# A change to a kernel

A Trainium2 kernel in raw Bass. Each change is traced through the code before it is run; then its result is given, and at the end why.

## The inputs

From the reference program:

~~~python
D_MODEL = 1024
BATCH = 1
SEQ = 128
DEPTH = 2
DEC_BATCH = 1
DEC_SEQ = 256
PAST_LEN = 128
GRID_W = 64
EPS = 1e-6
SSD_HEADS = 16
SSD_HEAD_DIM = 64
D_INNER = SSD_HEADS * SSD_HEAD_DIM
SSD_GROUPS = 2
HEADS_PER_GROUP = SSD_HEADS // SSD_GROUPS
SSD_STATE = 128
SSD_CONV = 3
SSD_CHUNK = 128
CONV_CH = D_INNER + 2 * SSD_GROUPS * SSD_STATE
MLA_HEADS = 16
Q_LORA = 384
KV_LORA = 256
QK_NOPE = 64
ROPE_DIM = 32
V_DIM = 64
ROPE_THETA = 10000.0
Q_BLOCK = 128
ATTN_SCALE = (QK_NOPE + ROPE_DIM) ** -0.5
FFT_GROUPS = 4
FFT_GROUP_W = 256
FFT_W = FFT_GROUPS * FFT_GROUP_W
D_FF = 2816
FFN_CONV = 3
N_BRANCH = 3
OFF_XBC = D_INNER
OFF_DT = OFF_XBC + CONV_CH
OFF_QD = OFF_DT + 2 * SSD_HEADS
OFF_KVD = OFF_QD + Q_LORA
OFF_FFT = OFF_KVD + KV_LORA + ROPE_DIM
IN_COLS = OFF_FFT + FFT_W
kernel_name = "hybrid_ssd_mla_fnet_diffusion_step"
~~~

The reference program's inputs, by name, type and shape:

~~~text
x_prompt: float32 [1, 128, 1024]
x_sample: float32 [1, 256, 1024]
cache_ckv: float32 [1, 2, 128, 256]
cache_kpe: float32 [1, 2, 128, 32]
state_ssm: float32 [1, 2, 2, 16, 64, 128]
c: float32 [1, 1024]
c_ctx: float32 [1024]
w_ada: float32 [2, 1024, 6144]
b_ada: float32 [2, 6144]
g_pre_mix: float32 [2, 1024]
g_post_mix: float32 [2, 1024]
g_pre_ffn: float32 [2, 1024]
g_post_ffn: float32 [2, 1024]
w_in: float32 [2, 1024, 4288]
w_gate: float32 [2, 1024, 3072]
b_gate: float32 [2, 3072]
w_o: float32 [2, 1024, 1024]
conv_ssd_w: float32 [2, 3, 1536]
conv_ssd_b: float32 [2, 1536]
dt_bias: float32 [2, 2, 16]
a_log: float32 [2, 2, 16]
d_skip: float32 [2, 16]
g_ssd_norm: float32 [2, 1024]
w_ssd_out: float32 [2, 1024, 1024]
g_q_norm: float32 [2, 384]
w_q_up: float32 [2, 384, 1536]
g_kv_norm: float32 [2, 256]
w_kv_up: float32 [2, 256, 2048]
w_mla_out: float32 [2, 1024, 1024]
w_fft_out: float32 [2, 1024, 1024]
w_up: float32 [2, 1024, 5632]
conv_ffn_w: float32 [2, 3, 5632]
conv_ffn_b: float32 [2, 5632]
w_down: float32 [2, 2816, 1024]
~~~

## The kernel

This version passes the check below. Parts that the changes do not touch are left out, as marked.

~~~python
from contextlib import ExitStack
import numpy as np
import concourse.bass as bass
from concourse import mybir
F32 = mybir.dt.float32
F32R = mybir.dt.float32r
BF16 = mybir.dt.bfloat16
ALU = mybir.AluOpType
ACT = mybir.ActivationFunctionType
AX = mybir.AxisListType
P = 128
LAYERS = 2
CTX, LAT, PAST = 128, 256, 128
T = CTX + LAT
KEYS = T + PAST
D = 1024
DB = D // P
# ... lines 18 to 22 left out
QL, KVL = 384, 256
QB, KVB = QL // P, KVL // P
XBC_B = 12
FF_B = 22
FF_H = FF_B // 2
# ... lines 28 to 31 left out
SEGS = ((0, CTX), (CTX, T))
CHUNKS = T // P
PROB = 3 * LAT + CTX
RING = 4
AHEAD = 2
STAGES = {}
TILES = 0
# ... lines 39 to 41 left out
    STAGES[_name] = (TILES, _count)
# ... lines 43 to 57 left out
for _name, _count in (("ident", 128), ("tri", 256), ("ones", 128), ("rope", T), ("dft_ch", 2 * 512),
# ... lines 59 to 62 left out
N_DFT = N_CONSTS - N_KEPT
class Signal:
    def __init__(self, sem, per_layer):
# ... lines 66 to 72 stand in the diff
    ctx = ExitStack()
    with ctx:
        def sb(name, shape, dt=F32):
# ... lines 76 to 78 left out
        def signal(name, per_layer):
            return Signal(sem(name), per_layer)
# ... lines 81 to 89 left out
        coef = sb("coef", [P, 6, DB, 2])
        h_hi = sb("h_hi", [P, DB, T], F32R)
        h_lo = sb("h_lo", [P, DB, T], F32R)
        in_hi = sb("in_hi", [P, DB * T + KVB * KEYS + QB * T], F32R)
        in_lo = sb("in_lo", [P, DB * T + KVB * KEYS + QB * T], F32R)
        y_hi, y_lo = (v[:, 0:FF_H * T].rearrange("p (k n) -> p k n", k=FF_H) for v in (in_hi, in_lo))
        kvq_hi, kvq_lo = (v[:, DB * T:] for v in (in_hi, in_lo))
        wide = sb("wide", [P, DB, T])
        mix = sb("mix", [P, DB, T])
        root = sb("root", [P, T])
        rstd = sb("rstd", [P, T])
# ... lines 101 to 104 left out
        low = mix[:, 0:KVB + QB, :]
# ... lines 106 to 148 left out
        ps = ctx.enter_context(nc.psum_tensor("ps", [P, 8, 512], F32))
# ... lines 150 to 157 left out
        ones = const("ones")
# ... lines 159 to 165 left out
        q_hi = kvq_hi[:, KVB * KEYS:].rearrange("p (k n) -> p k n", k=QB)
        q_lo = kvq_lo[:, KVB * KEYS:].rearrange("p (k n) -> p k n", k=QB)
# ... lines 168 to 172 left out
        used = signal("used", TILES)
        taken = signal("taken", TILES)
# ... lines 175 to 181 stand in the diff
        side_used = signal("side_used", SIDE)
# ... lines 183 to 189 stand in the diff
        kvq_hi_made = signal("kvq_hi_made", 5)
        kvq_lo_made = signal("kvq_lo_made", 5)
        y_value = signal("y_value", 2 * DB)
        y_hi_made = signal("y_hi_made", 4 * DB + FF_B)
        y_lo_made = signal("y_lo_made", 4 * DB + FF_B)
# ... lines 195 to 243 left out
        ch_made = signal("ch_made", CHUNKS * GROUPS)
        ch_taken = signal("ch_taken", CHUNKS * GROUPS)
# ... lines 246 to 254 stand in the diff
        mixed = signal("mixed", 1 + 2 * DB)
        dve_chain = signal("dve_chain", DVE_LINKS)
        act_chain = signal("act_chain", ACT_LINKS)
        def through(eng, stage, body):
            t, count = STAGES[stage]
            first, end = t, t + count
            while t % RING and t < end:
                body(t, t // RING, t % RING, t - first)
                t += 1
            turns = (end - t) // RING
            if turns > 1:
                with eng.Fori(0, turns) as r:
                    for j in range(RING):
                        body(r * RING + (t + j), r + t // RING, j, r * RING + (t + j - first))
                t += turns * RING
            while t < end:
                body(t, t // RING, t % RING, t - first)
# ... lines 272 to 277 stand in the diff
            settle(dve, dve_marks)
            return dve.engine_nop()
        def spread(ap, n):
            return ap.unsqueeze(2).broadcast_to([ap.shape[0], ap.shape[1], n])
        def repeat(ap, n):
            return ap.unsqueeze(1).broadcast_to([ap.shape[0], n, ap.shape[1]])
        def ssd(pe, L):
            for c in range(CHUNKS):
# ... lines 286 to 288 left out
                if c == 1:
                    pe.wait_ge(rows_out.sem, rows_out.at(L, 5))
# ... lines 291 to 306 left out
            pe.matmul(ps[:, 3, 96:192], ones, dts[:, 1, :], start=True, stop=True).then_inc(acum_sums.sem, 1)
# ... lines 308 to 337 left out
            def rows(u):
                c, g, d = UNITS[u]
                if u >= 2:
                    pe.wait_ge(decay_ready.sem, decay_ready.at(L, u - 1))
                for h in range(HALF):
                    bank = ps[:, 4 + 2 * (u % 2) + h // 4, :]
                    if h % 4 == 0:
                        pe.matmul(bank, ident_bf[:, :], repeat(far_bf[:, d, :], 4), start=True, stop=False)
                    at = c * 32 + d * 16 + g * HALF + h
                    for i in range(3):
                        m = pe.matmul(bank[:, h % 4 * P:(h % 4 + 1) * P],
                                      dta_parts[:, i, at:at + 1].broadcast_to([P, P]), tri_bf[:, d, :],
                                      start=False, stop=(h % 4 == 3 and i == 2))
                m.then_inc(rows_made.sem, 1)
# ... lines 352 to 367 left out
        def attention(pe, L, half, product, weights, tile_in):
            t0 = STAGES[f"heads{half}"][0]
            for i in range(4):
# ... lines 371 to 377 left out
                m.then_inc(used.sem, 1)
            for i in range(2):
# ... lines 380 to 384 left out
                m.then_inc(used.sem, 1)
            for i in range(2):
                t = t0 + 6 + i
                tile_in(L, t)
                for s in range(KEYS // P):
                    cols = slice(s * P, (s + 1) * P)
                    parts = []
# ... lines 392 to 395 left out
                m.then_inc(used.sem, 1)
# ... lines 397 to 447 left out
        def fourier(pe, L):
# ... lines 449 to 459 left out
            for b in range(DB):
                g, w = b // 2, (b % 2) * P
                if b >= 4:
                    pe.wait_ge(y_lo_made.sem, y_lo_made.at(L, 2 * DB + b - 3))
# ... lines 464 to 474 left out
        def up_stage(eng, half, body):
            t, count = STAGES[f"up{half}"]
            first, end = t, t + count
# ... lines 478 to 505 left out
        def lagged(eng, first, count, body):
            for t in range(first, first + RING):
                body(t, t // RING, t % RING, t - first)
            sub_stage(eng, first + RING, count - RING, lambda t, turn, j, k: body(t, turn, j, k + RING))
# ... lines 510 to 513 left out
        def gates(L, act, refill, stage, branch):
            def body(t, turn, j, k, i, is_gate):
                refill(L, t, turn, j)
                if is_gate:
                    act.wait_ge(taken.sem, taken.at(L, t + AHEAD))
                    act.activation(gate[:, :], ps[:, 2 * (j % 2), 0:T], ACT.Sigmoid,
                                   bias=param_at("b_gate", i + branch * DB, 1, 0)).then_inc(gate_made.sem, 1)
            pairs(act, stage, body)
        def pairs(eng, stage, body):
            t, count = STAGES[stage]
            first, end = t, t + count
# ... lines 525 to 536 left out
        def ssd_act(L, act, link):
# ... lines 538 to 552 left out
            for u, (c, g, d) in enumerate(UNITS):
# ... lines 554 to 558 left out
                for h in range(HALF):
                    at = c * 32 + d * 16 + g * HALF + h
                    m = act.activation(decay[:, u % 2 * HALF + h, :],
                                       ps[:, 4 + 2 * (u % 2) + h // 4, h % 4 * P:(h % 4 + 1) * P], ACT.Exp,
                                       bias=dts[:, 3, at:at + 1])
                m.then_inc(decay_ready.sem, 1)
        def attention_act(L, act, refill, half):
# ... lines 566 to 589 left out
            def max_row(h):
                act.wait_ge(max_turned.sem, max_turned.at(L, base + h + 1))
                act.activation(q_t[96:97, h, :], ps[96:97, 6, 0:T], ACT.Copy, scale=-1.0).then_inc(max_in.sem, 1)
# ... lines 593 to 606 left out
        def o_hi(L, b):
            nc.scalar.wait_ge(o_ready.sem, o_ready.at(L, 2 * b + 2))
            nc.scalar.activation(y_hi[:, b, :], wide[:, b, :], ACT.Copy).then_inc(y_hi_made.sem, 1)
        def y_los(L, n, value):
            dve = nc.vector
            for k in range(DB):
                dve.wait_ge(y_hi_made.sem, y_hi_made.at(L, n * DB + k + 1))
                dve.tensor_tensor(y_lo[:, k, :], value(k), y_hi[:, k, :].bitcast(F32), ALU.subtract)\
                   .then_inc(y_lo_made.sem, 1)
        def merge(L, stage, branch):
            dve = nc.vector
            def body(t, turn, j, k, i, is_gate):
# ... lines 619 to 621 left out
                if is_gate:
                    dve.wait_ge(gate_made.sem, gate_made.at(L, i + branch * DB + 1))
                    after(dve).then_inc(taken.sem, 1)
                    return
                dve.wait_ge(used.sem, used.at(L, t + 1))
                bank = ps[:, 2 * (j % 2), 0:T]
                if branch == 0:
                    dve.tensor_tensor(mix[:, i, :], gate[:, :], bank, ALU.mult).then_inc(taken.sem, 1)
                else:
                    dve.wait_ge(mixed.sem, mixed.at(L, i + (1 + (branch - 1) * DB)))
                    dve.tensor_tensor(gated[:, :], gate[:, :], bank, ALU.mult).then_inc(taken.sem, 1)
                    dve.wait_ge(taken.sem, taken.at(L, t + 1 + AHEAD))
                    dve.tensor_tensor(mix[:, i, :], mix[:, i, :], gated[:, :], ALU.add).then_inc(mixed.sem, 1)
            pairs(dve, stage, body)
            if branch == 0:
                after(dve).then_inc(mixed.sem, 1)
        def ssd_dve(L, dve, link):
# ... lines 639 to 732 left out
            for u, (c, g, d) in enumerate(UNITS):
                dve.wait_ge(decay_ready.sem, decay_ready.at(L, u + 1))
                buf = decay[:, u % 2 * HALF:(u % 2 + 1) * HALF, :]
                dve.tensor_tensor(buf, buf, repeat(cb[:, 2 * c + g, :], HALF), ALU.mult).then_inc(weighted.sem, 1)
# ... lines 737 to 743 left out
        def attention_dve(L, dve, link, split, tick_taken, half):
            t0 = STAGES[f"heads{half}"][0]
            for i in range(4):
# ... lines 747 to 755 left out
                dve.tensor_tensor(q_t[64:96, 2 * i:2 * i + 2, :], ps[64:96, b:b + 2, 0:T], repeat(rope[64:96, :], 2),
                                  ALU.mult).then_inc(q_rot.sem, 1)
                dve.wait_ge(q_rot.sem, q_rot.at(L, n + 2))
                tick_taken()
                dve.tensor_tensor(q_t[64:96, 2 * i:2 * i + 2, :], q_t[64:96, 2 * i:2 * i + 2, :], rot[64:96, :, :],
                                  ALU.add).then_inc(q_rot.sem, 1)
# ... lines 762 to 773 left out
            def o_lo(b):
                dve.wait_ge(y_hi_made.sem, y_hi_made.at(L, DB + b + 1))
                dve.tensor_tensor(y_lo[:, b, :], wide[:, b, :], y_hi[:, b, :].bitcast(F32), ALU.subtract)\
                   .then_inc(y_lo_made.sem, 1)
# ... lines 778 to 783 left out
            def normalise(h):
                dve.wait_ge(o_made.sem, o_made.at(L, base + h + 1))
                bank = ps[:, 4 + h % 2, 0:T]
# ... lines 787 to 808 left out
        def _(sp):
# ... lines 810 to 820 left out
        def _(pool):
# ... lines 822 to 824 left out
            def side_load(L, g):
                if g == 4:
                    pool.wait_ge(h_lo_made.sem, h_lo_made.at(L, DB))
# ... lines 828 to 841 left out
            with pool.Fori(0, LAYERS) as L:
# ... lines 843 to 858 left out
                pool.dma_start(o_ckv[L], ckv[:, :, 0:CTX]).then_inc(stored, 16)
# ... lines 860 to 871 left out
                settle(pool, pool_marks)
                pool.memset(v_tok[:, :, :, 1, :], 1.0).then_inc(kpe_spread.sem, 1)
                pool.wait_ge(kpe_spread.sem, kpe_spread.at(L, 2))
                settle(pool, pool_marks)
                pool.tensor_copy(k_t[64:96, :, :], repeat(kpe[64:96, :], HALF)).then_inc(kpe_spread.sem, 1)
                pool.wait_ge(o_made.sem, o_made.at(L, HEADS))
                settle(pool, pool_marks)
# ... lines 879 to 885 stand in the diff
            for j in range(AHEAD):
                pool.wait_ge(arrived[j].sem, 16 * (LAYERS * TURNS + 1))
        @block.tensor
        def _(pe):
            def product(out, blocks, first=True, last=True):
                for i, (ah, al, bh, bl) in enumerate(blocks):
                    start, stop = first and i == 0, last and i == len(blocks) - 1
                    pe.matmul(out, ah, bh, start=start, stop=False)
                    pe.matmul(out, ah, bl, start=False, stop=False)
                    m = pe.matmul(out, al, bh, start=False, stop=stop)
                return m
            def weights(j, k, n=P, at=None):
                lo = k * P if at is None else at
                return w_hi[:, j % AHEAD, lo:lo + n], w_lo[:, j % AHEAD, lo:lo + n]
            def tile_in(L, t):
                pe.wait_ge(lo_made.sem, lo_made.at(L, t + 1))
# ... lines 902 to 924 stand in the diff
                pe.wait_ge(side_in[g % 2].sem, side_in[g % 2].at(L, SIDE_ARRIVED[g]))
                for i in range(SIDE_TILES):
                    if g in (4, 5):
                        tile = side_three[g][:, i * 1024:(i + 1) * 1024] if i < 3 else side_last
                    else:
                        tile = side_slot[g % 2][:, i, :]
                    for kk in range(DB):
                        m = pe.matmul(ps[0:8, 5 + g % 2, 0:P], cond_pad[:, kk, 6 - 2 * i:14 - 2 * i],
                                      tile[:, kk * P:(kk + 1) * P], start=(i == 0 and kk == 0),
                                      stop=(i == SIDE_TILES - 1 and kk == DB - 1))
                m.then_inc(side_used.sem, 1)
            def columns(L, v):
                pe.wait_ge(rows_out.sem, rows_out.at(L, 2 * v + 2))
                if v:
                    pe.wait_ge(cols_taken.sem, cols_taken.at(L, v))
                for p in range(2):
                    m = pe.matmul(ps[:, 4, 8 * p:8 * p + 8], mod_rows[:, p, :], ident[0:8, 0:8], start=True, stop=True)
                m.then_inc(cols_made.sem, 1)
            pe.wait_ge(loaded, 48)
            pe.wait_ge(cond_ready, 2)
            pe.wait_ge(side_used.sem, 2)
# ... lines 946 to 1002 stand in the diff
                        pe.wait_ge(y_lo_made.sem, y_lo_made.at(L, 4 * DB + half * FF_H + 1 + k))
                        for b in range(DB):
                            wh, wl = weights(j, b)
                            m = product(ps[:, b, 0:T], [(wh, wl, y_hi[:, k, :], y_lo[:, k, :])],
                                        first=(k == 0), last=(k == FF_H - 1))
                        m.then_inc(used.sem, 1)
                    t0 = STAGES[f"down{half}"][0]
                    for k in range(FF_H):
# ... lines 1011 to 1018 stand in the diff
            def link(L, ins):
                steps[0] += 1
                ins.then_inc(act_chain.sem, 1)
                act.wait_ge(act_chain.sem, act_chain.at(L, steps[0]))
            def refill(L, t, turn, j):
                act.wait_ge(used.sem, used.at(L, t + 1))
                nxt = (j + AHEAD) % RING
                act.wait_ge(arrived[nxt].sem, arrived[nxt].at(L, 16 * (turn + (j + AHEAD) // RING + 1)))
                act.activation(w_hi[:, j % AHEAD, :], raw[:, nxt, :], ACT.Copy).then_inc(hi_made.sem, 1)
            def idle(L, stage):
                through(act, stage, lambda t, turn, j, k: refill(L, t, turn, j))
            def rows(L, g):
                act.wait_ge(side_used.sem, side_used.at(L, g + 3))
# ... lines 1032 to 1043 stand in the diff
            act.activation(cond_pad[:, :, 6:8], cond[:, :, :], ACT.Silu).then_inc(cond_ready, 1)
            for t in range(AHEAD):
                act.wait_ge(arrived[t].sem, 16)
# ... lines 1047 to 1058 stand in the diff
                       .then_inc(conv_mid.sem, 1)
                def xbc_silu(j, k):
                    act.wait_ge(conv_done.sem, conv_done.at(L, k + 1))
                    act.activation(xbc[:, k, :], conv[:, j % 2, :], ACT.Silu).then_inc(silu_done.sem, 1)
                def proj(t, turn, j, k):
                    refill(L, t, turn, j)
                    if not (isinstance(k, int) and k < 2):
# ... lines 1066 to 1069 left out
                t0 = STAGES["proj"][0]
                lagged(act, t0, XBC_B, proj)
                for k in range(XBC_B, 18):
                    t = t0 + k
                    refill(L, t, t // RING, t % RING)
                    if k == XBC_B:
                        xbc_silu(k - 1, k - 1)
                        bank = ps[:, 2 * (t % 2), :]
# ... lines 1078 to 1089 stand in the diff
                ssd_act(L, act, link)
# ... lines 1091 to 1104 stand in the diff
                def f_tile(t, turn, j, k):
                    refill(L, t, turn, j)
                    act.activation(wide[:, k, :], ps[:, 2 * (j % 2), 0:T], ACT.Copy).then_inc(f_ready.sem, 1)
                through(act, "f", f_tile)
                for i in range(CHUNKS * GROUPS):
                    act.wait_ge(ch_made.sem, ch_made.at(L, i + 1))
                    act.activation(f_ch[:, i // GROUPS, i % GROUPS, :], ps[:, 4 + i % 4, :], ACT.Copy)\
                       .then_inc(ch_taken.sem, 1)
                for b in range(DB):
# ... lines 1114 to 1137 stand in the diff
                        if a:
                            act.wait_ge(conv_done.sem, conv_done.at(L, k + (XBC_B + base + 1)))
                            act.activation(gate[:, :], conv[:, j % 2, :], ACT.Silu).then_inc(silu_done.sem, 1)
                        else:
                            act.wait_ge(ag_value.sem, ag_value.at(L, i + (half * FF_H + 1)))
                            act.activation(y_hi[:, i, :], gated[:, :], ACT.Copy).then_inc(y_hi_made.sem, 1)
                    def up(t, turn, j, k, a, i, half=half, base=base):
                        refill(L, t, turn, j)
                        first = isinstance(k, int)
                        if a and not (first and k < 2):
                            act.wait_ge(silu_done.sem, silu_done.at(L, i + (XBC_B + DB + half * FF_H)))
                        if not a and not (first and k < 2):
                            act.wait_ge(ag_value.sem, ag_value.at(L, i + half * FF_H))
                        centre(L, j, "ffn_w", "ffn_b", k + base)
                        if not (first and k == 0):
# ... lines 1153 to 1168 stand in the diff
            steps = [0]
            def link(L, ins):
                steps[0] += 1
                ins.then_inc(dve_chain.sem, 1)
                dve.wait_ge(dve_chain.sem, dve_chain.at(L, steps[0]))
# ... lines 1174 to 1177 left out
            def lo_part(out, value, hi):
                return dve.tensor_tensor(out, value, hi.bitcast(F32), ALU.subtract)
            def tick_taken():
                after(dve).then_inc(taken.sem, 1)
# ... lines 1182 to 1196 stand in the diff
                out = coef[:, 3 * which + (1, 0, 2)[kind], :, :]
                m = dve.tensor_tensor(out if kind == 0 else mod[:, :, :],
                                      ps[:, 4, 0:16].rearrange("p (k s) -> p k s", s=2),
                                      spread(param("b_ada", v * DB, DB), 2), ALU.add)
                m.then_inc(cols_taken.sem, 1)
                dve.wait_ge(cols_taken.sem, cols_taken.at(L, v + 1))
                if kind == 1:
                    link(L, dve.scalar_tensor_tensor(
                        out=out, in0=mod[:, :, :], scalar=1.0,
                        in1=spread(param(("g_pre_mix", "g_pre_ffn")[which], 0, DB), 2), op0=ALU.add, op1=ALU.mult))
                elif kind == 2:
# ... lines 1208 to 1220 stand in the diff
                for lo, hi in SEGS:
                    m = dve.scalar_tensor_tensor(out=buf[:, lo + 1:hi], in0=bank[:, lo:hi - 1],
                                                 scalar=param_at(w_name, k, 3, 0), in1=buf[:, lo + 1:hi],
                                                 op0=ALU.mult, op1=ALU.add)
                m.then_inc(conv_left.sem, 1)
                dve.wait_ge(conv_left.sem, conv_left.at(L, n + 1))
                for lo, hi in SEGS:
                    m = dve.scalar_tensor_tensor(out=buf[:, lo:hi - 1], in0=bank[:, lo + 1:hi],
# ... lines 1229 to 1237 left out
            for d in range(2):
                dve.tensor_copy(tri_bf[:, d, :], tri[d])
                dve.tensor_scalar(far_bf[:, d, :], tri[d], 1.0, 1e30, ALU.subtract, ALU.mult)
# ... lines 1241 to 1244 left out
                   .then_inc(lo_made.sem, 1)
            for _ in range(AHEAD):
# ... lines 1247 to 1259 stand in the diff
                    taps(L, k, j, "conv_w", k, None)
                t0 = STAGES["proj"][0]
# ... lines 1262 to 1266 left out
                bank = ps[:, 2 * (j % 2), :]
                dve.tensor_tensor(gated[64:96, :], bank[32:64, 0:T], rope[32:64, :], ALU.mult).then_inc(kpe_ready.sem, 1)
                dve.tensor_tensor(kpe[64:96, 0:T], bank[64:96, 0:T], rope[64:96, :], ALU.mult).then_inc(kpe_ready.sem, 1)
                dve.wait_ge(kpe_ready.sem, kpe_ready.at(L, 2))
                tick_taken()
                dve.tensor_tensor(kpe[64:96, 0:T], kpe[64:96, 0:T], gated[64:96, :], ALU.add).then_inc(kpe_ready.sem, 1)
                for k in range(KVB + QB):
# ... lines 1274 to 1276 left out
                    dve.wait_ge(used.sem, used.at(L, t + 1))
                    dve.tensor_copy(low[:, k, :], ps[:, 2 * (j % 2), 0:T]).then_inc(taken.sem, 1)
# ... lines 1279 to 1282 left out
                after(dve).then_inc(ckv_ready.sem, 1)
                for k in range(KVB):
                    after(dve).then_inc(kvq_value.sem, 1)
# ... lines 1286 to 1289 left out
                for k in range(QB):
                    dve.scalar_tensor_tensor(out=low[:, KVB + k, :], in0=low[:, KVB + k, :], scalar=param("g_q", k),
                                             in1=rstd[:, :], op0=ALU.mult, op1=ALU.mult).then_inc(kvq_value.sem, 1)
                for k in range(QB):
                    dve.wait_ge(kvq_hi_made.sem, kvq_hi_made.at(L, KVB + k + 1))
                    lo_part(q_lo[:, k, :], low[:, KVB + k, :], q_hi[:, k, :]).then_inc(kvq_lo_made.sem, 1)
                ssd_dve(L, dve, link)
                def z_tile(t, turn, j, k):
                    split(L, t, turn, j)
                    dve.wait_ge(silu_done.sem, silu_done.at(L, XBC_B + k + 1))
                    dve.tensor_tensor(wide[:, k, :], wide[:, k, :], conv[:, j % 2, :], ALU.mult).then_inc(y_value.sem, 1)
# ... lines 1301 to 1303 left out
                for k in range(DB):
                    dve.scalar_tensor_tensor(out=wide[:, k, :], in0=wide[:, k, :], scalar=param("g_ssd", k),
                                             in1=rstd[:, :], op0=ALU.mult, op1=ALU.mult).then_inc(y_value.sem, 1)
# ... lines 1307 to 1312 left out
                through(dve, "f", lambda t, turn, j, k: (split(L, t, turn, j),
# ... lines 1314 to 1316 left out
                merge(L, "out_fft", 2)
                y_los(L, 3, lambda k: mix[:, k, :])
                through(dve, "w_o", lambda t, turn, j, k: (split(L, t, turn, j),
                                                          dve.wait_ge(wo_ready.sem, wo_ready.at(L, k + 1)),
# ... lines 1321 to 1331 stand in the diff
                        dve.wait_ge(y_hi_made.sem, y_hi_made.at(L, i + (4 * DB + half * FF_H + 1)))
                        lo_part(y_lo[:, i, :], gated[:, :], y_hi[:, i, :]).then_inc(y_lo_made.sem, 1)
                    def up(t, turn, j, k, a, i, half=half):
                        split(L, t, turn, j)
                        taps(L, k + (XBC_B + half * FF_B), j, "ffn_w", k + half * FF_B, None)
                        if a:
                            if not (isinstance(i, int) and i == 0):
                                ag_lo(i - 1)
                        else:
                            if not (isinstance(i, int) and i == 0):
                                dve.wait_ge(y_lo_made.sem, y_lo_made.at(L, i + (4 * DB + half * FF_H)))
                            dve.wait_ge(silu_done.sem, silu_done.at(L, i + (XBC_B + DB + half * FF_H + 1)))
                            dve.tensor_tensor(gated[:, :], gate[:, :], conv[:, j % 2, :], ALU.mult)\
# ... lines 1345 to 1366 stand in the diff
    i = np.arange(n)
    angle = 2 * np.pi * ((i[:, None] * i[None, :]) % n) / n
    return np.cos(angle) * scale, np.sin(angle) * scale
# ... lines 1370 to 1374 left out
def constant_tables():
    out = np.zeros((P, N_CONSTS), np.float32)
    def put(name, value):
        at, n = CONSTS[name]
# ... lines 1379 to 1395 left out
    _, sign = rope_swap()
# ... lines 1397 to 1402 left out
def pack_weights(w):
    tiles = np.zeros((LAYERS * TILES, P, 1024), np.float32)
    swap, _ = rope_swap()
# ... lines 1406 to 1413 left out
        def cols(matrix, at, n=P):
# ... lines 1415 to 1433 left out
        for half in range(2):
# ... lines 1435 to 1451 left out
def pack_params(w):
    out = np.zeros((LAYERS, P, N_PARAMS), np.float32)
    def put(name, value):
        at, n = PARAMS[name]
        out[:, :, at:at + n] = value.transpose(1, 0, 2)
    def columns(v):
        return v.reshape(LAYERS, -1, P).transpose(2, 0, 1)
# ... lines 1459 to 1507 left out
~~~

## The check

Each version is built for the chip and then run in the instruction-level simulator with its race detector on. The run must end, and the outputs must be finite and agree with the reference within bounds. A version can fail by a data race, a semaphore race, a deadlock, NaN or inf, wrong values, a read of memory that it has not written, or a refusal by the build. The simulator fills memory that was never written with NaN and refuses most reads of bytes that still belong to an earlier tile. The race detector takes semaphore waits and drains, with what follows from them, as order. Queue order serves between TensorE's matmuls and transposes, except in the row-tile case below; on another engine it does not order a compute instruction's write after an earlier compute instruction's read, whatever the distance. It also counts as data races, when nothing orders them, two engines on one PSUM bank and 32-partition quadrant, reads included; two matmuls from different row tiles of one tiling mode into one bank and quadrant; and two Pool instructions in which different Q7 cores both read or both write the same 16 partitions, the cores being counted from each operand's start partition. A wait on an engine's compute instruction covers its earlier compute instructions. Most reads of SBUF or PSUM bytes last written under another tensor's name are refused, padding included.

## Change 1, to the kernel above

~~~diff
--- before.py
+++ after.py
@@ -66,7 +66,9 @@
         self.sem, self.per_layer = sem, per_layer
     def at(self, layer, n):
         return layer * self.per_layer + n
-DVE_LINKS = 61
+NORM_BLOCKS = (DB, KVB, QB, DB, DB, DB, DB)
+DOWN_ORDER = (7, 0, 1, 2, 3, 4, 5, 6)
+DVE_LINKS = 57
 ACT_LINKS = 0
 def build_program(nc, a_x, a_cond, a_state, a_ckv, a_kpe, a_params, a_consts, a_weights, a_ada,
                   o_x, o_ckv, o_kpe, o_state):
@@ -175,7 +177,7 @@
         ready = sem("ready")
         cond_ready = sem("cond_ready")
         pool_marks, pe_marks, dve_marks = sem("pool_marks"), sem("pe_marks"), sem("dve_marks")
-        squares = signal("squares", 7)
+        squares = signal("squares", sum(NORM_BLOCKS))
         sums = signal("sums", 7)
         roots = signal("roots", 7)
         side_in = [Signal(sem(f"side_in{i}"), 112) for i in range(2)]
@@ -183,7 +185,10 @@
         rows_out = signal("rows_out", SIDE)
         cols_made = signal("cols_made", SIDE // 2)
         cols_taken = signal("cols_taken", SIDE // 2)
+        cols_used = signal("cols_used", 2)
+        scaled_by = signal("scaled_by", 4 * DB)
         h_value = signal("h_value", 2 * DB)
+        h_latent = signal("h_latent", 2 * DB)
         h_hi_made = signal("h_hi_made", 2 * DB)
         h_lo_made = signal("h_lo_made", 2 * DB)
         kvq_value = signal("kvq_value", 5)
@@ -246,9 +251,10 @@
         pos_made = signal("pos_made", DB)
         wo_ready = signal("wo_ready", DB)
         down_made = signal("down_made", 2)
-        down_taken = signal("down_taken", 2)
-        x_ready = signal("x_ready", 1)
-        x_mid = signal("x_mid", 1)
+        down_taken = signal("down_taken", 1 + DB)
+        down_taken_act = signal("down_taken_act", 1)
+        x_ready = signal("x_ready", DB)
+        x_mid = signal("x_mid", DB)
         dt_abs = signal("dt_abs", 1)
         dt_exp = signal("dt_exp", 2)
         to_end = signal("to_end", 1)
@@ -272,6 +278,10 @@
                 t += 1
         def at_tile(slot, name="raw"):
             return raw[:, slot % RING, :]
+        def anew(eng, L):
+            return eng.snap(L, min_val=0, max_val=LAYERS - 1)
+        def squares_at(L, n, i):
+            return squares.at(L, sum(NORM_BLOCKS[:n - 1]) + i)
         def settle(eng, mark):
             eng.sem_inc(mark, 1)
         def after(dve):
@@ -879,7 +889,7 @@
                 pool.dma_start(dft, a_consts[:, N_KEPT:]).then_inc(dft_in.sem, 16)
                 for g in range(6, SIDE):
                     side_load(L, g)
-            pool.wait_ge(x_ready.sem, LAYERS * x_ready.per_layer)
+            pool.wait_ge(x_ready.sem, x_ready.at(LAYERS, DB))
             pool.dma_start(o_x, x[:, :, :]).then_inc(stored, 16)
             pool.wait_ge(stored, 16 * (2 * LAYERS + 1))
             pool.wait_ge(state_out.sem, LAYERS * 32)
@@ -902,23 +912,34 @@
                 pe.wait_ge(taken.sem, taken.at(L, t + 1))
             def bank(j):
                 return 2 * (j % AHEAD)
-            def project(L, stage, hi, lo, n=T):
+            def tile_product(t, j, hi, lo, parts=None):
+                for kk in range(DB):
+                    if parts:
+                        pe.wait_ge(parts[0].sem, parts[1] + kk)
+                    m = product(ps[:, bank(j), 0:T], [(*weights(j, kk), hi[:, kk, :], lo[:, kk, :])],
+                                first=(kk == 0), last=(kk == DB - 1))
+                m.then_inc(used.sem, 1)
+            def project(L, stage, hi, lo, parts=None, behind=None):
                 def body(t, turn, j, k):
                     tile_in(L, t)
-                    product(ps[:, bank(j), 0:n], [(*weights(j, kk), hi[:, kk, 0:n], lo[:, kk, 0:n])
-                                                  for kk in range(DB)]).then_inc(used.sem, 1)
+                    tile_product(t, j, hi, lo, parts if isinstance(k, int) and k == 0 else None)
+                    if behind:
+                        behind(k)
                 through(pe, stage, body)
-            def norm_sum(L, n, blocks, sq):
-                pe.wait_ge(squares.sem, squares.at(L, n))
-                for kk in range(blocks):
-                    m = pe.matmul(ps[:, 7, 0:T], ones, sq[:, kk, :], start=(kk == 0), stop=(kk == blocks - 1))
-                m.then_inc(sums.sem, 1)
-            def out_project(L, stage):
+            def norm_sum(L, n, sq, order=None, only=None):
+                blocks = NORM_BLOCKS[n - 1]
+                order = order or range(blocks)
+                for i in range(blocks) if only is None else only:
+                    pe.wait_ge(squares.sem, squares_at(L, n, i + 1))
+                    m = pe.matmul(ps[:, 7, 0:T], ones, sq[:, order[i], :], start=(i == 0), stop=(i == blocks - 1))
+                    if i == blocks - 1:
+                        m.then_inc(sums.sem, 1)
+            def out_project(L, stage, branch):
                 def body(t, turn, j, k):
                     tile_in(L, t)
-                    hi, lo = (h_hi, h_lo) if j % 2 == 0 else (y_hi, y_lo)
-                    product(ps[:, bank(j), 0:T], [(*weights(j, kk), hi[:, kk, :], lo[:, kk, :])
-                                                  for kk in range(DB)]).then_inc(used.sem, 1)
+                    first = isinstance(k, int) and k == 1
+                    tile_product(t, j, *((h_hi, h_lo) if j % 2 == 0 else (y_hi, y_lo)),
+                                 (y_lo_made, y_lo_made.at(L, branch * DB + 1)) if first else None)
                 assert STAGES[stage][0] % 2 == 0
                 through(pe, stage, body)
             def side(L, g):
@@ -946,57 +967,49 @@
             with pe.Fori(0, LAYERS) as L:
                 side(L, 0)
                 side(L, 1)
-                norm_sum(L, 1, DB, wide)
+                norm_sum(L, 1, wide)
                 columns(L, 0)
                 side(L, 2)
                 side(L, 3)
                 columns(L, 1)
-                pe.wait_ge(h_lo_made.sem, h_lo_made.at(L, DB))
-                settle(pe, pe_marks)
-                project(L, "proj", h_hi, h_lo)
-                norm_sum(L, 2, KVB, mix[:, KVB + QB:, :])
+                project(L, "proj", h_hi, h_lo, (h_lo_made, h_lo_made.at(L, 1)))
+                norm_sum(L, 2, mix[:, KVB + QB:, :])
                 side(L, 4)
-                norm_sum(L, 3, QB, mix[:, KVB + QB:, :])
+                norm_sum(L, 3, mix[:, KVB + QB:, :])
                 ssd(pe, L)
                 pe.wait_ge(y_added.sem, y_added.at(L, 2 * CHUNKS - 1))
-                project(L, "z", h_hi, h_lo)
-                norm_sum(L, 4, DB, mix)
+                project(L, "z", h_hi, h_lo,
+                        behind=lambda k: norm_sum(L, 4, mix, only=(k - 2,)) if k >= 2 else None)
+                norm_sum(L, 4, mix, only=(DB - 2, DB - 1))
                 side(L, 5)
-                pe.wait_ge(y_lo_made.sem, y_lo_made.at(L, DB))
-                out_project(L, "out_ssd")
+                out_project(L, "out_ssd", 0)
                 columns(L, 2)
                 pe.wait_ge(cols_taken.sem, cols_taken.at(L, 3))
                 attention(pe, L, 0, product, weights, tile_in)
                 attention(pe, L, 1, product, weights, tile_in)
-                pe.wait_ge(y_lo_made.sem, y_lo_made.at(L, 2 * DB))
-                out_project(L, "out_mla")
+                out_project(L, "out_mla", 1)
                 project(L, "f", h_hi, h_lo)
                 fourier(pe, L)
-                pe.wait_ge(y_lo_made.sem, y_lo_made.at(L, 3 * DB))
-                out_project(L, "out_fft")
+                out_project(L, "out_fft", 2)
                 side(L, 6)
-                pe.wait_ge(y_lo_made.sem, y_lo_made.at(L, 4 * DB))
-                project(L, "w_o", y_hi, y_lo)
-                norm_sum(L, 5, DB, mix)
+                project(L, "w_o", y_hi, y_lo, (y_lo_made, y_lo_made.at(L, 3 * DB + 1)),
+                        behind=lambda k: norm_sum(L, 5, mix, only=(k - 1,)) if k else None)
+                norm_sum(L, 5, mix, only=(DB - 1,))
                 side(L, 7)
                 columns(L, 3)
                 side(L, 8)
-                norm_sum(L, 6, DB, mix)
+                norm_sum(L, 6, mix)
                 side(L, 9)
                 columns(L, 4)
-                pe.wait_ge(h_lo_made.sem, h_lo_made.at(L, 2 * DB))
                 for half in range(2):
                     if half:
                         pe.wait_ge(down_taken.sem, down_taken.at(L, 1))
-                        side(L, 11)
-                    project(L, f"up{half}", h_hi, h_lo)
+                        pe.wait_ge(down_taken_act.sem, down_taken_act.at(L, 1))
+                    project(L, f"up{half}", h_hi, h_lo, None if half else (h_lo_made, h_lo_made.at(L, DB + 1)))
+                    side(L, 10 + half)
+                    pe.wait_ge(rows_out.sem, rows_out.at(L, 11 + half))
                     if half == 0:
-                        side(L, 10)
                         pe.wait_ge(cols_taken.sem, cols_taken.at(L, 5))
-                        pe.wait_ge(rows_out.sem, rows_out.at(L, 11))
-                    else:
-                        columns(L, 5)
-                        pe.wait_ge(cols_taken.sem, cols_taken.at(L, 6))
                     pe.wait_ge(taken.sem, taken.at(L, STAGES[f"down{half}"][0] + AHEAD))
                     def down(t, turn, j, k, half=half):
                         pe.wait_ge(lo_made.sem, lo_made.at(L, t + 1))
@@ -1011,8 +1024,8 @@
                         down(t0 + k, (t0 + k) // RING, (t0 + k) % RING, k)
                     m = pe.matmul(ps[0:1, 7, 510:511], ones[:, 0:1], ones[:, 0:1], start=True, stop=True)
                     m.then_inc(down_made.sem, 1)
-                pe.wait_ge(down_taken.sem, down_taken.at(L, 2))
-                norm_sum(L, 7, DB, mix)
+                norm_sum(L, 7, mix, DOWN_ORDER)
+                columns(L, 5)
         @block.scalar
         def _(act):
             steps = [0]
@@ -1032,12 +1045,28 @@
                 if g >= 2:
                     act.wait_ge(cols_made.sem, cols_made.at(L, g // 2))
                 act.activation(mod_rows[:, g % 2, :], ps[0:8, 5 + g % 2, 0:P], ACT.Copy).then_inc(rows_out.sem, 1)
-            def norm(L, n, src, width, sq, groups=()):
+            def square(sq, src):
                 act.activation(sq, src, ACT.Square).then_inc(squares.sem, 1)
-                for g in groups:
-                    rows(L, g)
+            def norm(L, n, width):
                 act.wait_ge(sums.sem, sums.at(L, n))
-                act.activation(root[:, :], ps[:, 7, 0:T], ACT.Sqrt, scale=1.0 / width, bias=eps[:, 0:1]).then_inc(roots.sem, 1)
+                act.activation(root[:, :], ps[:, 7, 0:T], ACT.Sqrt, scale=1.0 / width, bias=eps[:, 0:1])\
+                   .then_inc(roots.sem, 1)
+            def modulate(L, which):
+                def hi(k):
+                    n = which * DB + k + 1
+                    act.wait_ge(h_value.sem, h_value.at(L, n))
+                    act.wait_ge(h_latent.sem, h_latent.at(L, n))
+                    act.activation(h_hi[:, k, :], wide[:, k, :], ACT.Copy).then_inc(h_hi_made.sem, 1)
+                for k in range(DB):
+                    act.wait_ge(scaled_by.sem, scaled_by.at(L, 2 * which * DB + k + 1))
+                    if k == 0:
+                        act.wait_ge(cols_used.sem, cols_used.at(L, which + 1))
+                    act.activation(wide[:, k, CTX:T], wide[:, k, CTX:T], ACT.Identity,
+                                   scale=coef[:, 3 * which, k, 1:2], bias=coef[:, 3 * which + 1, k, 1:2])\
+                       .then_inc(h_latent.sem, 1)
+                    if k:
+                        hi(k - 1)
+                hi(DB - 1)
             eps = stat[:, 63:64]
             act.wait_ge(loaded, 48)
             act.wait_ge(ready, 1)
@@ -1047,12 +1076,15 @@
                 act.activation(w_hi[:, t, :], raw[:, t, :], ACT.Copy).then_inc(hi_made.sem, 1)
             with act.Fori(0, LAYERS) as L:
                 act.wait_ge(params_in.sem, params_in.at(L, 16))
-                norm(L, 1, x[:, :, :], D, wide[:, :, :], (0, 1))
+                for k in range(DB):
+                    act.wait_ge(x_ready.sem, x_ready.at(L, k + 1))
+                    square(wide[:, k, :], x[:, k, :])
+                rows(L, 0)
+                rows(L, 1)
+                norm(L, 1, D)
                 rows(L, 2)
                 rows(L, 3)
-                for k in range(DB):
-                    act.wait_ge(h_value.sem, h_value.at(L, k + 1))
-                    act.activation(h_hi[:, k, :], wide[:, k, :], ACT.Copy).then_inc(h_hi_made.sem, 1)
+                modulate(L, 0)
                 def centre(L, j, w_name, b_name, k):
                     act.activation(conv[:, j % 2, :], ps[:, 2 * (j % 2), 0:T], ACT.Identity,
                                    scale=param_at(w_name, k, 3, 1), bias=param_at(b_name, k, 1, 0))\
@@ -1078,12 +1110,17 @@
                         act.activation(dt_t[:, :], bank[0:32, 0:T], ACT.Copy)
                         act.activation(kpe_raw[64:96, :], bank[64:96, 0:CTX], ACT.Copy).then_inc(misc_copied.sem, 1)
                 act.wait_ge(taken.sem, taken.at(L, t0 + 18 + AHEAD))
-                norm(L, 2, low[:, 0:KVB, :], KVL, mix[:, KVB + QB:KVB + QB + KVB, :])
+                for k in range(KVB):
+                    square(mix[:, KVB + QB + k, :], low[:, k, :])
+                norm(L, 2, KVL)
                 act.wait_ge(kvq_value.sem, kvq_value.at(L, 2))
                 act.wait_ge(cache_in.sem, cache_in.at(L, 32))
                 for k in range(KVB):
                     act.activation(ckv_hi[:, k, :], ckv[:, k, :], ACT.Copy).then_inc(kvq_hi_made.sem, 1)
-                norm(L, 3, low[:, KVB:, :], QL, mix[:, KVB + QB:, :], (4,))
+                for k in range(QB):
+                    square(mix[:, KVB + QB + k, :], low[:, KVB + k, :])
+                rows(L, 4)
+                norm(L, 3, QL)
                 act.wait_ge(kvq_value.sem, kvq_value.at(L, 5))
                 for k in range(QB):
                     act.activation(q_hi[:, k, :], low[:, KVB + k, :], ACT.Copy).then_inc(kvq_hi_made.sem, 1)
@@ -1091,14 +1128,20 @@
                 def z_tile(t, turn, j, k):
                     refill(L, t, turn, j)
                     act.activation(conv[:, j % 2, :], ps[:, 2 * (j % 2), 0:T], ACT.Silu).then_inc(silu_done.sem, 1)
+                    if k:
+                        z_square(k - 1)
+                def z_square(k):
+                    act.wait_ge(y_value.sem, y_value.at(L, k + 1))
+                    square(mix[:, k, :], wide[:, k, :])
                 through(act, "z", z_tile)
-                act.wait_ge(y_value.sem, y_value.at(L, DB))
-                norm(L, 4, wide[:, :, :], D, mix[:, :, :])
-                act.wait_ge(y_value.sem, y_value.at(L, 2 * DB))
+                z_square(DB - 1)
+                norm(L, 4, D)
                 for k in range(DB):
+                    act.wait_ge(y_value.sem, y_value.at(L, DB + k + 1))
                     act.activation(y_hi[:, k, :], wide[:, k, :], ACT.Copy).then_inc(y_hi_made.sem, 1)
                 rows(L, 5)
                 gates(L, act, refill, "out_ssd", 0)
+                L = anew(act, L)
                 attention_act(L, act, refill, 0)
                 attention_act(L, act, refill, 1)
                 gates(L, act, refill, "out_mla", 1)
@@ -1114,24 +1157,29 @@
                     act.wait_ge(pos_made.sem, pos_made.at(L, b + 1))
                     act.activation(y_hi[:, b, :], ps[:, 4 + b % 4, 0:T], ACT.Copy).then_inc(y_hi_made.sem, 1)
                 gates(L, act, refill, "out_fft", 2)
-                act.wait_ge(mixed.sem, mixed.at(L, 1 + 2 * DB))
                 for k in range(DB):
+                    act.wait_ge(mixed.sem, mixed.at(L, 1 + DB + k + 1))
+                    if k == 0:
+                        act.wait_ge(used.sem, used.at(L, STAGES["w_o"][0]))
                     act.activation(y_hi[:, k, :], mix[:, k, :], ACT.Copy).then_inc(y_hi_made.sem, 1)
                 rows(L, 6)
                 def wo_tile(t, turn, j, k):
                     refill(L, t, turn, j)
+                    if k == 0:
+                        act.wait_ge(y_lo_made.sem, y_lo_made.at(L, 4 * DB))
+                    square(mix[:, k, :], ps[:, 2 * (j % 2), 0:T])
                     act.activation(wide[:, k, :], ps[:, 2 * (j % 2), 0:T], ACT.Copy).then_inc(wo_ready.sem, 1)
                 through(act, "w_o", wo_tile)
-                act.wait_ge(wo_ready.sem, wo_ready.at(L, DB))
-                act.wait_ge(y_lo_made.sem, y_lo_made.at(L, 4 * DB))
-                norm(L, 5, wide[:, :, :], D, mix[:, :, :])
+                L = anew(act, L)
+                norm(L, 5, D)
                 rows(L, 7)
-                act.wait_ge(x_mid.sem, x_mid.at(L, 1))
-                norm(L, 6, x[:, :, :], D, mix[:, :, :], (8,))
+                for k in range(DB):
+                    act.wait_ge(x_mid.sem, x_mid.at(L, k + 1))
+                    square(mix[:, k, :], x[:, k, :])
+                rows(L, 8)
+                norm(L, 6, D)
                 rows(L, 9)
-                for k in range(DB):
-                    act.wait_ge(h_value.sem, h_value.at(L, DB + k + 1))
-                    act.activation(h_hi[:, k, :], wide[:, k, :], ACT.Copy).then_inc(h_hi_made.sem, 1)
+                modulate(L, 1)
                 for half in range(2):
                     base = half * FF_B
                     def finish(j, k, a, i, half=half, base=base):
@@ -1153,16 +1201,17 @@
                             finish(j + 1, k - 1, not a, i if not a else i - 1)
                     up_stage(act, half, up)
                     finish(STAGES[f"up{half}"][0] + FF_B - 1, FF_B - 1, False, FF_H - 1)
-                    if half == 0:
-                        rows(L, 10)
+                    rows(L, 10 + half)
                     t0 = STAGES[f"down{half}"][0]
                     for k in range(FF_H):
                         refill(L, t0 + k, (t0 + k) // RING, (t0 + k) % RING)
                     if half == 0:
-                        rows(L, 11)
-                act.wait_ge(down_taken.sem, down_taken.at(L, 2))
-                norm(L, 7, wide[:, :, :], D, mix[:, :, :])
-                act.wait_ge(x_ready.sem, x_ready.at(L, 1))
+                        act.wait_ge(down_made.sem, down_made.at(L, 1))
+                        act.activation(wide[:, 4:8, :], ps[:, 4:8, 0:T], ACT.Copy).then_inc(down_taken_act.sem, 1)
+                for i, b in enumerate(DOWN_ORDER):
+                    act.wait_ge(down_taken.sem, down_taken.at(L, i + 2))
+                    square(mix[:, b, :], wide[:, b, :])
+                norm(L, 7, D)
             assert steps[0] == ACT_LINKS, steps
         @block.vector
         def _(dve):
@@ -1182,15 +1231,23 @@
             def norm(L, n):
                 dve.wait_ge(roots.sem, roots.at(L, n))
                 link(L, dve.reciprocal(rstd[:, :], root[:, :]))
+            def times_rstd(n, k, src):
+                dve.tensor_tensor(wide[:, k, :], src[:, k, :], rstd[:, :], ALU.mult).then_inc(scaled_by.sem, 1)
             def modulate(L, which):
-                for k in range(DB):
-                    for s, (lo, hi) in enumerate(SEGS):
-                        m = dve.tensor_scalar(wide[:, k, lo:hi], wide[:, k, lo:hi], coef[:, 3 * which, k, s:s + 1],
-                                              coef[:, 3 * which + 1, k, s:s + 1], ALU.mult, ALU.add)
-                    m.then_inc(h_value.sem, 1)
-                for k in range(DB):
+                def lo(k):
                     dve.wait_ge(h_hi_made.sem, h_hi_made.at(L, which * DB + k + 1))
                     lo_part(h_lo[:, k, :], wide[:, k, :], h_hi[:, k, :]).then_inc(h_lo_made.sem, 1)
+                times_rstd(L, 0, x)
+                for k in range(DB):
+                    if k + 1 < DB:
+                        times_rstd(L, k + 1, x)
+                    dve.wait_ge(scaled_by.sem, scaled_by.at(L, 2 * which * DB + k + 1))
+                    dve.tensor_scalar(wide[:, k, 0:CTX], wide[:, k, 0:CTX], coef[:, 3 * which, k, 0:1],
+                                      coef[:, 3 * which + 1, k, 0:1], ALU.mult, ALU.add).then_inc(h_value.sem, 1)
+                    if k >= 2:
+                        lo(k - 2)
+                lo(DB - 2)
+                lo(DB - 1)
             def vector(L, v):
                 which, kind = v // 3, v % 3
                 dve.wait_ge(cols_made.sem, cols_made.at(L, v + 1))
@@ -1208,13 +1265,16 @@
                     link(L, dve.tensor_tensor(out, mod[:, :, :],
                                               spread(param(("g_post_mix", "g_post_ffn")[which], 0, DB), 2), ALU.mult))
             def residual(L, which, signal_):
-                link(L, dve.tensor_tensor(wide[:, :, :], wide[:, :, :], repeat(rstd[:, :], DB), ALU.mult))
+                times_rstd(L, 0, wide)
                 for k in range(DB):
+                    if k + 1 < DB:
+                        times_rstd(L, k + 1, wide)
+                    dve.wait_ge(scaled_by.sem, scaled_by.at(L, (2 * which + 1) * DB + k + 1))
                     for s, (lo, hi) in enumerate(SEGS):
                         m = dve.scalar_tensor_tensor(out=x[:, k, lo:hi], in0=wide[:, k, lo:hi],
                                                      scalar=coef[:, 3 * which + 2, k, s:s + 1], in1=x[:, k, lo:hi],
                                                      op0=ALU.mult, op1=ALU.add)
-                m.then_inc(signal_.sem, 1)
+                    m.then_inc(signal_.sem, 1)
             def taps(L, n, j, w_name, k, last):
                 dve.wait_ge(conv_mid.sem, conv_mid.at(L, n + 1))
                 bank, buf = ps[:, 2 * (j % 2), :], conv[:, j % 2, :]
@@ -1247,13 +1307,15 @@
                 tick_taken()
                 after(dve).then_inc(side_used.sem, 1)
             after(dve).then_inc(caches_free.sem, 1)
+            for _ in range(DB):
+                after(dve).then_inc(x_ready.sem, 1)
             with dve.Fori(0, LAYERS) as L:
                 dve.wait_ge(params_in.sem, params_in.at(L, 16))
                 settle(dve, dve_marks)
                 norm(L, 1)
-                link(L, dve.tensor_tensor(wide[:, :, :], x[:, :, :], repeat(rstd[:, :], DB), ALU.mult))
                 vector(L, 0)
                 vector(L, 1)
+                after(dve).then_inc(cols_used.sem, 1)
                 modulate(L, 0)
                 def conv_tile(t, turn, j, k):
                     split(L, t, turn, j)
@@ -1321,11 +1383,11 @@
                                                           tick_taken()))
                 norm(L, 5)
                 residual(L, 0, x_mid)
-                dve.wait_ge(x_mid.sem, x_mid.at(L, 1))
+                dve.wait_ge(x_mid.sem, x_mid.at(L, DB))
                 vector(L, 3)
                 norm(L, 6)
-                link(L, dve.tensor_tensor(wide[:, :, :], x[:, :, :], repeat(rstd[:, :], DB), ALU.mult))
                 vector(L, 4)
+                after(dve).then_inc(cols_used.sem, 1)
                 modulate(L, 1)
                 for half in range(2):
                     def ag_lo(i, half=half):
@@ -1345,22 +1407,24 @@
                                .then_inc(ag_value.sem, 1)
                     up_stage(dve, half, up)
                     ag_lo(FF_H - 1)
-                    if half:
-                        vector(L, 5)
                     t0 = STAGES[f"down{half}"][0]
                     for k in range(FF_H):
                         split(L, t0 + k, (t0 + k) // RING, (t0 + k) % RING)
                         tick_taken()
                     dve.wait_ge(down_made.sem, down_made.at(L, half + 1))
                     if half == 0:
-                        dve.tensor_copy(wide[:, :, :], ps[:, :, 0:T]).then_inc(down_taken.sem, 1)
+                        dve.tensor_copy(wide[:, 0:4, :], ps[:, 0:4, 0:T]).then_inc(down_taken.sem, 1)
                         dve.wait_ge(down_taken.sem, down_taken.at(L, 1))
+                        dve.wait_ge(down_taken_act.sem, down_taken_act.at(L, 1))
                     else:
-                        dve.tensor_tensor(wide[:, :, :], wide[:, :, :], ps[:, :, 0:T], ALU.add)\
-                           .then_inc(down_taken.sem, 1)
+                        for b in DOWN_ORDER:
+                            dve.tensor_tensor(wide[:, b, :], wide[:, b, :], ps[:, b, 0:T], ALU.add)\
+                               .then_inc(down_taken.sem, 1)
+                dve.wait_ge(down_taken.sem, down_taken.at(L, 1 + DB))
                 norm(L, 7)
+                vector(L, 5)
                 residual(L, 1, x_ready)
-                dve.wait_ge(x_ready.sem, x_ready.at(L, 1))
+                dve.wait_ge(x_ready.sem, x_ready.at(L, 2 * DB))
                 after(dve).then_inc(caches_free.sem, 1)
             assert steps[0] == DVE_LINKS, steps
 def dft(n, scale):
~~~

### Trace

1. Hunks in order.
- Constants: NORM_BLOCKS and DOWN_ORDER are new, DVE_LINKS goes 61 to 57.
- Signals: squares becomes per block (45 a layer). cols_used, scaled_by, h_latent and down_taken_act are new. x_ready and x_mid count 8 a layer, and down_taken counts 9.
- Helpers anew and squares_at are added.
- Pool: the final x_ready wait changes its value.
- PE helpers: tile_product with an optional per-block wait `parts`, project with `behind`, norm_sum with `only` and `order`, and out_project with a branch.
- PE body: block waits on h_lo_made and y_lo_made are removed, side 11 and columns 5 move.
- ScalarE: square and norm are split, modulate takes the latent columns of wide, z_square is added, and squares come from PSUM in w_o. Half of the down copy (banks 4 to 7) also moves here.
- VectorE: times_rstd, modulate, residual, down adds per bank, and vector 5 moves.

2. Are the x_ready counts right? VectorE adds 8 before the loop and 8 per layer, in `residual(L, 1, x_ready)`. ScalarE waits for 8L+k+1, so layer 0 uses the initial 8 and layer 1 uses 9 to 16. Pool waits for `x_ready.at(LAYERS, DB)` = 24 = 8+16, and VectorE's closing wait is 8L+16. These agree.

3. scaled_by, 32 a layer: modulate 0 gives 1 to 8, residual 0 gives 9 to 16, modulate 1 gives 17 to 24, residual 1 gives 25 to 32. The waits `2*which*DB+k+1` and `(2*which+1)*DB+k+1` give the same numbers.

4. Are both writers of wide[:, k] in modulate ordered with the readers? VectorE writes columns 0:CTX and signals h_value, while ScalarE writes CTX:T and signals h_latent. `hi(k)` waits for both before reading the block. VectorE's `lo(k)` waits for h_hi_made, which implies both. For coef, ScalarE waits for cols_used after vector 0 and vector 1. That part is ordered.

5. DVE_LINKS: four whole-tile links go (two multiplications by rstd before modulate, one in each of two residual calls). 61-4 = 57, so the assert holds.

6. norm_sum with `only` needs static indices, because `order[i]` indexes a range. Tiles: proj has 18 (`range(XBC_B, 18)`), z 8, each out stage 16, each heads stage 8, f 8, w_o 8, up 22, down 11. Taken in program order the starts are 0, 18, 26, 42, 50, 58, 74, 82, 98, 106, 128, 139, 161, and the total is 172 = 43 turns of 4. z starts at 18: tiles 18 and 19 run statically, then (26-20)//4 = 1 turn, which is not above 1, so the rest is static too. w_o at 98 behaves the same. `k >= 2` and `k - 1` therefore see ints.

7. z deadlock? After tile k PE waits for square k-2. ScalarE issues that in z_tile(k-1), after used for tile k-1, and it needs y_value k-1 from VectorE. Nothing there needs PE tile k+1, so it flows.

8. Do the first-tile waits fire? out_project tests `isinstance(k, int) and k == 1`. The starts 26, 58 and 82 are all 2 mod 4, so tiles k=0 and k=1 are static and the wait is emitted. w_o at 98 and up0 at 106 have a static k=0. These close.

9. proj is the remaining user: `project(L, "proj", h_hi, h_lo, (h_lo_made, h_lo_made.at(L, 1)))`. Its start is 0: the prelude loads slots 0 and 1 as tiles 0 and 1, and proj is the first consumer. In `through`, `while t % RING and t < end` does nothing at t=0. turns = 18//4 = 4, so `with eng.Fori(0, turns) as r` runs with `k = r * RING + (t + j - first)`. For j=0 that is an expression on the loop register, not an int. `parts if isinstance(k, int) and k == 0 else None` therefore yields None. The static tail has only k=16 and 17, which do not match either. No h_lo_made wait is emitted anywhere in proj.

10. Does another wait cover it? The diff deletes `pe.wait_ge(h_lo_made.sem, h_lo_made.at(L, DB))`. Before proj, columns(L, 1) waits for rows_out 4 and cols_taken 1. `tile_in(L, 0)` waits for lo_made 1 and taken 1, both supplied in layer 0 by the prelude; tile 1 likewise. VectorE's vector(L, 1) needs cols_made 2 from the columns call just before proj, and only afterwards come cols_used and modulate. ScalarE writes h_hi[:, 0] only after scaled_by, cols_used and h_value. PE thus reads h_hi and h_lo in tile 0 while ScalarE and VectorE have yet to write them, with no semaphore between. Layer 1 has the same gap. The overview page of the Trainium skill says engines run in parallel and synchronise only through semaphores, and calls unsynced access to one memory a hazard.

11. Remaining places, briefly. Side 11 goes to bank 6 after up1, which uses banks 0 and 2. PE then waits for rows_out 12 before down1. columns 5 writes bank 4 after all eight squares of norm 7, each of which follows its down_taken. The split down copy gives VectorE banks 0 to 3 and ScalarE 4 to 7, so they share no bank, and PE waits for both. In w_o, ScalarE's square and copy of the bank both precede wo_ready, for which VectorE waits before its tick. Pool's loads of side 4 and 5 are partly left out and are not judged.

12. Weighing: the missing wait before proj is certain on every schedule. Tile 0's reads of h_hi and h_lo are unordered with the modulate writes. In layer 0 those bytes may also be unwritten, so NaN or an unwritten read could be what the simulator meets instead. The root is an unordered read and write pair, and a data race is the likeliest report, with an unwritten read next. Everything else examined looks ordered.

Verdict before the run: it fails with a data race (chance of passing: 5 in 100).

### Result

The version read memory that it had not written, or went out of bounds.

~~~text
RuntimeError: Attempt to read data for sbuf tensor h_hi (id: 16) accessed memory that's uninitialized
~~~

## Trying a fix

Step 9 found this: `proj` starts at tile 0, so `through` gives its `body` only register expressions and then k = 16 and 17, and no `h_lo_made` wait is emitted. The message's `h_hi` is then read unwritten. One wait for all eight `h_lo` blocks before the loop supplies the order, because each follows its `h_hi` block.

~~~diff
--- before.py
+++ after.py
@@ -973,5 +973,7 @@
                 side(L, 3)
                 columns(L, 1)
-                project(L, "proj", h_hi, h_lo, (h_lo_made, h_lo_made.at(L, 1)))
+                pe.wait_ge(h_lo_made.sem, h_lo_made.at(L, DB))
+                settle(pe, pe_marks)
+                project(L, "proj", h_hi, h_lo)
                 norm_sum(L, 2, mix[:, KVB + QB:, :])
                 side(L, 4)
~~~

TensorE now reaches tile 0 only after eight `h_lo_made` counts of the layer, and each implies both writers of its block of `wide` and the `h_hi` copy. Nothing in `modulate` waits for a `proj` tile, so no cycle arises. The per-block waits elsewhere stay, since `out_*`, `w_o` and `up0` peel their first tiles. The remaining risk is a later fault that the early stop hid, in the split copies or the left-out lines; a pass is somewhat likelier than not. Chance of passing: 72 in 100.

The patched version passed the check.

The pass confirms that the missing `h_lo_made` order before `proj` was the fault; the patched version was not run on a chip. The patch cures it but adds more order than needed: tile 0 now waits for all eight blocks, so this stage gives up the block-by-block overlap. A static first tile in `proj` would keep it. `settle(pe, pe_marks)` was not tested alone, so no run shows a need for it.

## Why change 1 failed

The rule is in the code: a guard on a static `k` emits its waits only if the tile that it names lies outside `eng.Fori`. Before the change, a stage-wide wait for `h_lo_made.at(L, DB)` protected these reads. The overview page of the Trainium skill adds that engines synchronise only through semaphores. With nothing to order these reads, a chip may multiply stale bytes and give wrong results (not run).

The trace in hindsight. Steps 9 and 10 found the missing wait; step 12 picked the wrong form. It ranked "a data race is the likeliest report, with an unwritten read next" and called the bytes only possibly unwritten, although it admitted that the simulator might meet the unwritten read.

Step 10 had the facts to decide. Tile 0's waits were supplied in the prelude, while the first `h_hi` write lies behind cols_made 2, which PE signals just before `proj`, and then behind work on two more engines. Layer 0 is the first use of `h_hi`, so the read can reach NaN-filled bytes before any write exists.

`anew` was listed in step 1 and never examined; the patched version keeps it as it was and passes. The recounted stage starts, the 57 links and the `x_ready` and `scaled_by` counts hold.

To carry over. When a whole-stage wait becomes one guarded by a static index, check for each stage whether the guarded tile runs outside the hardware loop. If the unguarded read is of a buffer's first contents and the writer's chain starts only just before it, forecast an unwritten read ahead of a race.
